# A change to a kernel

A Trainium2 kernel in Tile for eight cores. Each change is traced through the code before it is run; then its result is given, and at the end why.

## The inputs

From the reference program:

~~~python
D_MODEL = 1024
BATCH = 1
SEQ = 2048
DEPTH = 1
D_MIX = D_MODEL
D_A = D_MIX // 4
D_B = D_MIX // 4
D_C = D_MIX // 2
A_HEADS = 4
A_HEAD_DIM = D_A // A_HEADS
SGU_CHUNK = 128
CONV_WIDTH = 31
C_HEADS = 4
C_HEAD_DIM = D_C // C_HEADS
HGRN_CHUNK = 64
LN_EPS = 1e-5
DEEPNORM_ALPHA = (2 * DEPTH) ** 0.25
DEEPNORM_BETA = (8 * DEPTH) ** -0.25
SPLIT_SIZES = (D_A, D_A, D_A, D_B, D_B, D_B, D_C, D_C, D_C, D_C)
D_IN = 3 * D_A + 3 * D_B + 4 * D_C
kernel_name = "hybrid_sgu_conformer_hgrn2_deepnorm"
_first_inputs = setup_float32
_narrow_inputs = setup_float32
~~~

The reference program's inputs, by name, type and shape, before any split over the cores:

~~~text
x: bfloat16 [1, 2048, 1024]
w_in: bfloat16 [1, 1024, 3584]
sgu_ln_g: bfloat16 [1, 256]
sgu_ln_b: bfloat16 [1, 256]
sgu_w: bfloat16 [1, 4, 128, 128]
sgu_b: bfloat16 [1, 4, 128]
conv_w: bfloat16 [1, 31, 256]
conv_b: bfloat16 [1, 256]
conv_ln_g: bfloat16 [1, 256]
conv_ln_b: bfloat16 [1, 256]
hgrn_lb: bfloat16 [1, 512]
hgrn_norm_g: bfloat16 [1, 512]
w_out: bfloat16 [1, 1024, 1024]
post_ln_g: bfloat16 [1, 1024]
post_ln_b: bfloat16 [1, 1024]
~~~

## The kernel

This version passes the check below.

~~~python
import ml_dtypes
import numpy as np
import concourse.bass as bass
import concourse.tile as tile
from concourse import mybir
from concourse.libnrt import PhysicalAddress, get_dma_mask_from_physical
from concourse.replica_groups import logical_to_physical_core_id
F32 = mybir.dt.float32
BF = mybir.dt.bfloat16
U8 = mybir.dt.uint8
AF = mybir.ActivationFunctionType
ALU = mybir.AluOpType
ET = mybir.EngineType
ALPHA = 2.0 ** 0.25
EPS = 1e-5
GROUPS = [list(range(8))]
LEVELS = [1, 2, 4, 8, 16]
SEND_GROUPS = [[1], [4, 5], [2, 3, 6, 7]]
def input_shard_spec():
    return {}
def _consts():
    eye = np.eye(128, dtype=np.float32)
    m32 = np.zeros((128, 32), np.float32)
    m32[np.arange(128), np.arange(128) % 32] = 1.0
    f = np.concatenate([eye, np.triu(np.ones((128, 128), np.float32)), m32], axis=1).astype(ml_dtypes.bfloat16)
    m = np.zeros((128, len(LEVELS), 64), np.uint8)
    for li, h in enumerate(LEVELS):
        ts = [t for t in range(128) if (t // h) % 2 == 1]
        for j, t in enumerate(ts):
            lo = (t // (2 * h)) * 2 * h
            m[lo:lo + h, li, j] = 1
    mb = m.reshape(128, -1).view(ml_dtypes.bfloat16)
    return np.ascontiguousarray(np.concatenate([f, mb], axis=1))
def _route_to_rank0(arm, rank):
    base = arm.logical - arm.logical % 8
    dst = logical_to_physical_core_id(base, arm.node_id_4)
    src = logical_to_physical_core_id(base + rank, arm.node_id_4)
    return dst, get_dma_mask_from_physical(src, dst)
def kernel(tc, ins, outs):
    nc = tc.nc
    out = outs[0]
    x, w_in, w_out = ins["x"], ins["w_in"], ins["w_out"]
    v, s, g, te = nc.vector, nc.scalar, nc.gpsimd, nc.tensor
    NCST = 288 + len(LEVELS) * 32
    const_d = nc.inline_tensor(_consts(), name="const_c")
    with (
        tc.tile_pool(name="cst", bufs=1) as cst,
        tc.tile_pool(name="wts", bufs=1) as wts,
        tc.tile_pool(name="act", bufs=1) as act,
        tc.tile_pool(name="lvl", bufs=2) as lvl,
        tc.tile_pool(name="mp", bufs=3) as mp,
        tc.tile_pool(name="dr", bufs=1, space=bass.MemoryType.DRAM) as dr,
        tc.tile_pool(name="pj", bufs=2, space=bass.MemoryType.PSUM) as pj,
        tc.tile_pool(name="ps", bufs=2, space=bass.MemoryType.PSUM) as ps,
        tc.tile_pool(name="pz", bufs=1, space=bass.MemoryType.PSUM) as pz,
    ):
        kon = cst.tile([128, NCST], BF, name="kon")
        nc.scalar.dma_start(out=kon[:, 0:128], in_=const_d[:, 0:128])
        ident, caus, m32 = kon[:, 0:128], kon[:, 128:256], kon[:, 256:288]
        maskt = kon[:, 288:NCST].bitcast(U8).rearrange("p (l j) -> p l j", j=64)
        wg = {}
        win = w_in.rearrange("o (k p) e -> p (o k) e", p=128)
        wg["cf"] = wts.tile([128, 8, 512], BF, name="w_cf")
        nc.scalar.dma_start(out=wg["cf"][:, 0:4, 0:256], in_=win[:, 0:4, 2048:2304])
        s.preload_act_table_set("sigmoid_and_others")
        ones = cst.tile([128, 256], BF, name="ones")
        v.memset(ones[:], 1.0)
        xn = act.tile([128, 2, 1024], BF, name="xn")
        xh = act.tile([32, 1024], BF, name="xh")
        v.memset(xh[:].bitcast(F32), 0.0)
        cwr = cst.tile([64, 128], BF, name="cwr")
        v.memset(cwr[:].bitcast(F32), 0.0)
        vec = cst.tile([10, 128], BF, name="vec")
        for gi in range(8):
            na = 4 if gi < 7 else 3
            if gi % 2 == 0:
                eng = g
            else:
                eng = nc.scalar
            eng.dma_start(out=cwr[8 * gi:8 * gi + 8, 0:32 * na].rearrange("b (a c) -> b a c", c=32),
                          in_=ins["conv_w"][0, 4 * gi:4 * gi + na, :].rearrange("a (b c) -> b a c", c=32))
        g.dma_start(out=vec[0:2, :], in_=ins["conv_b"].rearrange("o (c p) -> (o c) p", p=128))
        g.dma_start(out=vec[2:4, :], in_=ins["conv_ln_g"].rearrange("o (c p) -> (o c) p", p=128))
        g.dma_start(out=vec[4:6, :], in_=ins["conv_ln_b"].rearrange("o (c p) -> (o c) p", p=128))
        g.dma_start(out=vec[6:10, :], in_=ins["hgrn_norm_g"].rearrange("o (c p) -> (o c) p", p=128))
        pid = nc.sync.partition_id()
        xrows = x.rearrange("b s d -> (b s) d")
        nc.sync.dma_start(out=xn[:, 0, :], in_=xrows[bass.ds(pid * 256, 128), :])
        nc.sync.dma_start(out=xn[:, 1, :], in_=xrows[bass.ds(pid * 256 + 128, 128), :])
        hoff = nc.sync.snap((pid + 7) % 8)
        def load_w(name, lo, n=512, parts=1, eng=nc.sync):
            t = wts.tile([128, 8, n], BF, name="w_" + name)
            m = n // parts
            for i in range(parts):
                eng.dma_start(out=t[:, :, i * m:(i + 1) * m], in_=win[:, :, lo + i * m:lo + (i + 1) * m])
            wg[name] = t
        one_n = cst.tile([128, 128], BF, name="one_n")
        v.memset(one_n[:], 1.0 / 128)
        one_c = cst.tile([128, 128], BF, name="one_c")
        v.memset(one_c[:], 1.0 / 256)
        epsc = cst.tile([128, 1], F32, name="epsc")
        v.memset(epsc[:], EPS)
        mhalf = cst.tile([128, 4], F32, name="mhalf")
        v.memset(mhalf[:], -0.5)
        sfx = act.tile([128, 4, 258], F32, name="sfx")
        v.memset(sfx[:, :, 256:258], 1.0)
        hb = act.tile([128, 2, 292], BF, name="hb")
        v.memset(hb[:, :, 288:292].bitcast(F32), 0.0)
        pre_s = act.tile([128, 8, 64], BF, name="pre_s")
        v.memset(pre_s[:, 0, :].bitcast(F32), 0.0)
        suf = act.tile([128, 4, 256], F32, name="suf")
        g.memset(suf[:], 1.0)
        xT = act.tile([128, 8, 288], BF, name="xT")
        fT = act.tile([128, 4, 256], F32, name="fT")
        pre = act.tile([128, 4, 256], BF, name="pre")
        kT = act.tile([128, 4, 256], BF, name="kT")
        qT = act.tile([128, 4, 256], BF, name="qT")
        kk = act.tile([128, 4, 256], BF, name="kk")
        qq = act.tile([128, 4, 256], BF, name="qq")
        V = act.tile([128, 2, 512], BF, name="V")
        P = act.tile([128, 8, 128], BF, name="P")
        P01 = act.tile([128, 4, 128], BF, name="P01")
        msg = act.tile([128, 8, 66], BF, name="msg")
        got = act.tile([128, 8, 66], BF, name="got")
        run = act.tile([128, 7, 64], F32, name="run")
        Sb = act.tile([128, 8, 64], BF, name="Sb")
        sg = act.tile([128, 2, 288], BF, name="sg")
        yT = act.tile([128, 8, 256], BF, name="yT")
        agT = act.tile([128, 2, 256], BF, name="agT")
        bgT = act.tile([128, 2, 256], BF, name="bgT")
        cgT = act.tile([128, 4, 256], BF, name="cgT")
        hs = act.tile([128, 8, 286], BF, name="hs")
        vg = act.tile([128, 2, 256], BF, name="vg")
        vn = act.tile([128, 2, 256], BF, name="vn")
        uT = act.tile([128, 2, 256], BF, name="uT")
        wT = cst.tile([128, 4, 128], BF, name="wT")
        vT = cst.tile([128, 10], F32, name="vT")
        vga = cst.tile([128, 4], F32, name="vga")
        cb = act.tile([128, 2, 256], BF, name="cb")
        cen = act.tile([128, 2, 256], BF, name="cen")
        every = [wts.tile([128, 8, 1024], BF, name=f"every{t}") for t in range(2)]
        own = pid == 0
        orow = out.rearrange("b (r t p) d -> p (b r) t d", r=8, t=2)
        hdr = dr.tile([256, 292], BF, name="hdr")
        def projT(name, b0, nb, off=32, n=256, pool=None, tag="pj"):
            p = (pool or pj).tile([128, nb, n], F32, tag=tag, name="p_" + name)
            for b in range(nb):
                for k in range(8):
                    te.matmul(p[:, b, :], lhsT=wg[name][:, k, (b0 + b) * 128:(b0 + b + 1) * 128],
                              rhs=xT[:, k, off:off + n], start=(k == 0), stop=(k == 7))
            return p
        def projN(name, t, lo, n):
            p = pj.tile([128, n], F32, tag="pj", name="pn_" + name)
            for k in range(8):
                te.matmul(p[:], lhsT=xT[:, k, 32 + t * 128:160 + t * 128], rhs=wg[name][:, k, lo:lo + n],
                          start=(k == 0), stop=(k == 7))
            return p
        with tc.collective(replica_groups=GROUPS, shared_outs=[got[:], Sb[:]] + [e[:, 1:8, :] for e in every], sems=14) as cc:
            with tc.manual_schedule():
                own_s = nc.scalar.snap(nc.scalar.partition_id()) == 0
                warm = pj.tile([128, 256], F32, tag="pj", name="p_warm")
                for _ in range(14):
                    te.matmul(warm[:], lhsT=ones[:, 0:128], rhs=ones[:], start=True, stop=True)
                nc.sync.dma_start(out=wg["cf"][:, 4:8, 0:256], in_=win[:, 4:8, 2048:2304])
                nc.sync.dma_start(out=wg["cf"][:, :, 256:512], in_=win[:, :, 2304:2560])
                nc.sync.dma_start(out=xh[:, :], in_=xrows[bass.ds(hoff * 256 + 224, 32), :], cond=(pid > 0))
                nc.sync.dma_start(out=kon[:, 128:NCST], in_=const_d[:, 128:NCST])
                load_w("cq", 1536, parts=2)
                load_w("bv", 768, parts=2)
                load_w("ci", 2560)
                load_w("auv", 0)
                load_w("ag", 512, 256)
                for t in range(2):
                    for half in range(2):
                        p = (pj if t == 0 else ps).tile([128, 4, 128], BF, tag="ps" if t else "pj", name="p_xt")
                        for k in range(4):
                            kx = half * 4 + k
                            te.transpose(p[:, k, :], xn[:, t, kx * 128:(kx + 1) * 128], ident)
                        v.tensor_copy(out=xT[:, half * 4:half * 4 + 4, 32 + t * 128:160 + t * 128], in_=p[:])
                T = {1: fT}
                def f_proj(hp):
                    if hp:
                        return projT("cf", hp * 2, 2)
                    p = pj.tile([128, 2, 256], F32, tag="pj", name="p_cf0")
                    for t in range(2):
                        for b in range(2):
                            for k in range(8):
                                te.matmul(p[:, b, t * 128:(t + 1) * 128], lhsT=wg["cf"][:, k, b * 128:(b + 1) * 128],
                                          rhs=xT[:, k, 32 + t * 128:160 + t * 128], start=(k == 0), stop=(k == 7))
                    return p
                def f_half(hp, p):
                    h2 = slice(hp * 2, hp * 2 + 2)
                    s.activation(out=fT[:, h2, :], in_=p[:], func=AF.Sigmoid)
                    s.activation(out=kT[:, h2, :], in_=p[:], func=AF.Sigmoid, scale=-1.0)
                    s.activation(out=pre[:, h2, :], in_=p[:], func=AF.Sigmoid)
                    for hd in range(hp * 2, hp * 2 + 2):
                        v.tensor_tensor_scan(out=sfx[:, hd, 0:256][:, ::-1], data0=fT[:, hd, ::-1], data1=ones[:],
                                             initial=1.0, op0=ALU.mult, op1=ALU.mult)
                    v.tensor_tensor(out=kk[:, h2, :], in0=kT[:, h2, :], in1=sfx[:, h2, 1:257], op=ALU.mult)
                p = f_proj(0)
                f_half(0, p)
                p1 = f_proj(1)
                pw = ps.tile([128, 64], BF, tag="ps", name="p_cw")
                te.transpose(pw[:], cwr[:], ident[0:64, 0:64])
                cwT = cst.tile([128, 64], BF, name="cwT")
                v.tensor_scalar(out=cwT[:], in0=pw[:], scalar1=0.5, scalar2=None, op0=ALU.mult)
                wst = cst.tile([128, 64, 32], BF, name="wst")
                g.tensor_tensor(out=wst[:], in0=m32.unsqueeze(1).broadcast_to([128, 64, 32]),
                                in1=cwT[:].unsqueeze(2).broadcast_to([128, 64, 32]), op=ALU.mult)
                f_half(1, p1)
                s.preload_act_table_set("silu_and_others")
                p = ps.tile([128, 8, 32], BF, tag="ps", name="p_xt")
                for k in range(8):
                    te.transpose(p[:, k, :], xh[:, k * 128:(k + 1) * 128], ident[0:32, 0:32])
                v.tensor_copy(out=xT[:, :, 0:32], in_=p[:])
                for l in range(1, 8):
                    tl = act.tile([128, 4, 256 >> l], F32 if l == 7 else BF, name=f"T{l}")
                    pv_ = T[1 << (l - 1)][:].rearrange("p h (b two) -> p h b two", two=2)
                    v.tensor_tensor(out=tl[:], in0=pv_[:, :, :, 0], in1=pv_[:, :, :, 1], op=ALU.mult)
                    T[1 << l] = tl
                for u in range(2):
                    v.tensor_copy(out=msg[:, u::2, 64:66].bitcast(F32), in_=sfx[:, :, 0:1])
                for hp in range(2):
                    p = projT("cq", hp * 2, 2)
                    s.activation(out=qT[:, hp * 2:hp * 2 + 2, :], in_=p[:], func=AF.Silu)
                Ms, pend = {}, {}
                def views(h):
                    return lambda ap: ap[:].rearrange("p n (b two h) -> p n b two h", two=2, h=h)
                def up(h):
                    bv, nb = views(h), 128 // h
                    M = mp.tile([128, 4, 256], BF, name="M")
                    Ms[h] = M
                    Mv, prev, sufv, qv, kv = bv(M), bv(pre), bv(suf), bv(qT), bv(kT)
                    if h == 1:
                        g.tensor_copy(out=Mv[:, :, :, 0, :], in_=kv[:, :, :, 0, :])
                        g.tensor_copy(out=sufv[:, :, :, 0, :], in_=prev[:, :, :, 1, :])
                    else:
                        g.tensor_tensor(out=Mv[:, :, :, 0, :], in0=kv[:, :, :, 0, :], in1=sufv[:, :, :, 0, :], op=ALU.mult)
                    v.tensor_tensor(out=Mv[:, :, :, 1, :], in0=qv[:, :, :, 1, :], in1=prev[:, :, :, 1, :], op=ALU.mult)
                    if h < 128:
                        Tv = T[h][:].rearrange("p n (b two) -> p n b two", two=2)
                        if h > 1:
                            g.tensor_tensor(out=sufv[:, :, :, 0, :], in0=sufv[:, :, :, 0, :],
                                            in1=Tv[:, :, :, 1].unsqueeze(3).broadcast_to([128, 4, nb, h]), op=ALU.mult)
                        v.tensor_tensor(out=prev[:, :, :, 1, :], in0=prev[:, :, :, 1, :],
                                        in1=Tv[:, :, :, 0].unsqueeze(3).broadcast_to([128, 4, nb, h]), op=ALU.mult)
                    else:
                        v.tensor_tensor(out=qq[:, :, 0:128], in0=qT[:, :, 0:128], in1=pre[:, :, 0:128], op=ALU.mult)
                def gram(h):
                    M = Ms[h]
                    if h < 32:
                        pm = ps.tile([128, 8, 64], F32, tag="ps", name="p_m")
                        for t in range(2):
                            for hd in range(4):
                                r = M[:, hd, t * 128:(t + 1) * 128].rearrange("p (b two h) -> p b two h", two=2, h=h)[:, :, 1, :]
                                te.matmul(pm[:, t * 4 + hd, :], lhsT=M[:, hd, t * 128:(t + 1) * 128], rhs=r, start=True, stop=True)
                    elif h < 128:
                        pm = ps.tile([128, 8, 64], F32, tag="ps", name="p_m")
                        for b in range(64 // h):
                            lo = 2 * h * b
                            for t in range(2):
                                for hd in range(4):
                                    te.matmul(pm[lo:lo + h, t * 4 + hd, 0:h], lhsT=M[:, hd, t * 128 + lo:t * 128 + lo + h],
                                              rhs=M[:, hd, t * 128 + lo + h:t * 128 + lo + 2 * h], start=True, stop=True, tile_position=(0, lo))
                    else:
                        pm = ps.tile([128, 4, 128], F32, tag="ps", name="p_m2")
                        for hd in range(4):
                            te.matmul(pm[:, hd, :], lhsT=M[:, hd, 0:128], rhs=M[:, hd, 128:256], start=True, stop=True)
                    pend[h] = pm
                def merge(h):
                    pm = pend[h]
                    if h < 32:
                        Pv = P[:].rearrange("p n (b two h) -> p n b two h", two=2, h=h)[:, :, :, 1, :]
                        mk = maskt[:, LEVELS.index(h), :].rearrange("p (b h) -> p b h", h=h).unsqueeze(1).broadcast_to([128, 8, 64 // h, h])
                        v.copy_predicated(out=Pv, mask=mk, data=pm[:].rearrange("p n (b h) -> p n b h", h=h))
                    elif h < 128:
                        for b in range(64 // h):
                            lo = 2 * h * b
                            s.copy(out=P[lo:lo + h, :, lo + h:lo + 2 * h], in_=pm[lo:lo + h, :, 0:h])
                    else:
                        s.copy(out=P01[:], in_=pm[:])
                        for hd in range(4):
                            s.activation(out=qq[:, hd, 128:256], in_=Ms[128][:, hd, 128:256], func=AF.Copy, scale=T[128][:, hd, 0:1])
                def diag(t):
                    pd = ps.tile([128, 4, 128], F32, tag="ps", name="p_d")
                    for h in range(4):
                        te.matmul(pd[:, h, :], lhsT=kT[:, h, t * 128:(t + 1) * 128], rhs=qT[:, h, t * 128:(t + 1) * 128], start=True, stop=True)
                    v.tensor_tensor(out=P[:, t * 4:t * 4 + 4, :], in0=pd[:], in1=ident.unsqueeze(1).broadcast_to([128, 4, 128]), op=ALU.mult)
                sgp = []
                def glu(c):
                    p = projT("bv", 2 + c, 1, off=0, n=288)
                    s.activation(out=sg[:, c, :], in_=p[:, 0, :], func=AF.Tanh, scale=0.5)
                def val(c):
                    sgp.append(projT("bv", c, 1, off=0, n=288, pool=pz, tag=f"z0{c}"))
                def hmul(c):
                    v.scalar_tensor_tensor(out=hb[:, c, 0:288], in0=sg[:, c, :], scalar=1.0, in1=sgp[c][:, 0, :], op0=ALU.add, op1=ALU.mult)
                def ci(t):
                    p = projN("ci", t, 0, 512)
                    s.copy(out=V[:, t, :], in_=p[:])
                def vgate(t):
                    p = projN("auv", t, 256, 256)
                    s.activation(out=vg[:, t, :], in_=p[:], func=AF.Gelu_apprx_tanh)
                glu(0)
                up(1)
                diag(0)
                diag(1)
                glu(1)
                gram(1)
                up(2)
                merge(1)
                val(0)
                gram(2)
                up(4)
                merge(2)
                val(1)
                hmul(0)
                gram(4)
                up(8)
                hmul(1)
                merge(4)
                load_w("bg", 1280, 256)
                load_w("cg", 3072)
                nc.sync.dma_start(out=hdr[:].rearrange("(c p) t -> p c t", p=128), in_=hb[:])
                sw = cst.tile([128, 4, 128], BF, name="sw")
                nc.sync.dma_start(out=sw[:], in_=ins["sgu_w"].rearrange("o h t s -> t (o h) s"))
                lng = cst.tile([128, 256], BF, name="lng")
                lnb = cst.tile([128, 256], BF, name="lnb")
                nc.sync.dma_start(out=lng[:], in_=ins["sgu_ln_g"].broadcast_to([128, 256]))
                nc.sync.dma_start(out=lnb[:], in_=ins["sgu_ln_b"].broadcast_to([128, 256]))
                for a in range(4):
                    nc.sync.dma_start(out=hs[32 * a:32 * a + 32, :, :], in_=hdr[:].rearrange("(b c) t -> c b t", c=32)[:, :, a:a + 286])
                bsb = cst.tile([128, 2, 128], BF, name="bsb")
                for h in range(4):
                    nc.sync.dma_start(out=bsb[64 * (h % 2):64 * (h % 2) + 64, h // 2, :],
                                      in_=ins["sgu_b"][0, h:h + 1, :].broadcast_to([64, 128]))
                ci(0)
                pk = pz.tile([128, 8, 128], BF, tag="z10", name="p_k")
                for hd in range(4):
                    for t in range(2):
                        te.transpose(pk[:, hd * 2 + t, :], kk[:, hd, t * 128:(t + 1) * 128], ident)
                kn = act.tile([128, 8, 128], BF, name="kn")
                s.copy(out=kn[:, 0:4, :], in_=pk[:, 0:4, :])
                s.copy(out=kn[:, 4:8, :], in_=pk[:, 4:8, :])
                gram(8)
                up(16)
                merge(8)
                ci(1)
                s.preload_act_table_set("gelu_apprx_tanh_and_others")
                gram(16)
                up(32)
                merge(16)
                vgate(0)
                pS = pz.tile([128, 4, 128], F32, tag="z11", name="p_S")
                for hd in range(4):
                    for t in range(2):
                        te.matmul(pS[:, hd, :], lhsT=kn[:, hd * 2 + t, :], rhs=V[:, t, hd * 128:(hd + 1) * 128], start=(t == 0), stop=(t == 1))
                s.copy(out=msg[:, :, 0:64], in_=pS[:].rearrange("p h (u v) -> p (h u) v", u=2))
                gram(32)
                merge(32)
                up(64)
                inc = cc.remote_dma_broadcast_einops(got[:], msg[:], remote_sem=cc.sems[0], rearrange="R P S F -> S P R F")
                cc.wait_inc(cc.sems[0], inc, acquire=[got[:]])
                wo = wts.tile([128, 8, 1024], BF, name="wo")
                wor = w_out.rearrange("o (k p) e -> p (o k) e", p=128)
                g.dma_start(out=wo[:, 0:4, :], in_=wor[:, 0:4, :])
                vgate(1)
                gram(64)
                merge(64)
                up(128)
                pv = pz.tile([128, 10], BF, tag="z10", name="p_v")
                te.transpose(pv[:], vec[:], ident[0:10, 0:10])
                v.tensor_copy(out=vT[:], in_=pv[:])
                v.tensor_scalar(out=vga[:], in0=vT[:, 6:10], scalar1=1.0 / ALPHA, scalar2=None, op0=ALU.mult)
                p = projT("auv", 0, 2)
                s.activation(out=uT[:], in_=p[:], func=AF.Gelu_apprx_tanh)
                s.preload_act_table_set("silu_and_others")
                mva = act.tile([128, 2, 2], F32, name="mva")
                for t in range(2):
                    st = act.tile([128, 6], F32, name=f"st{t}")
                    v.bn_stats(out=st[:], in_=vg[:, t, :])
                    v.bn_aggr(out=mva[:, t, :], in_=st[:])
                v.tensor_scalar(out=mva[:, :, 1], in0=mva[:, :, 1], scalar1=EPS, scalar2=None, op0=ALU.add)
                g.tensor_tensor(out=mva[:, :, 1], in0=mva[:, :, 1], in1=mhalf[:, 0:2], op=ALU.pow)
                v.tensor_copy(out=run[:, 0, :], in_=got[:, 0, 0:64])
                for j in range(1, 7):
                    v.scalar_tensor_tensor(out=run[:, j, :], in0=run[:, j - 1, :], scalar=got[:, j, 64:66].bitcast(F32),
                                           in1=got[:, j, 0:64], op0=ALU.mult, op1=ALU.add)
                v.tensor_copy(out=pre_s[:, 1:8, :], in_=run[:])
                inc = cc.remote_dma_broadcast_einops(Sb[:], pre_s[:], remote_sem=cc.sems[1], rearrange="R P S F -> S P R F")
                cc.wait_inc(cc.sems[1], inc, acquire=[Sb[:]])
                g.dma_start(out=wo[:, 4:8, :], in_=wor[:, 4:8, :])
                pg = cst.tile([128, 1024], BF, name="pg")
                pb = cst.tile([128, 1024], BF, name="pb")
                g.dma_start(out=pg[:], in_=ins["post_ln_g"].broadcast_to([128, 1024]))
                g.dma_start(out=pb[:], in_=ins["post_ln_b"].broadcast_to([128, 1024]))
                for t in range(2):
                    v.tensor_scalar(out=vn[:, t, :], in0=vg[:, t, :], scalar1=mva[:, t, 0:1], scalar2=mva[:, t, 1:2], op0=ALU.subtract, op1=ALU.mult)
                v.tensor_tensor(out=vn[:], in0=vn[:], in1=lng[:].unsqueeze(1).broadcast_to([128, 2, 256]), op=ALU.mult)
                v.tensor_tensor(out=vn[:], in0=vn[:], in1=lnb[:].unsqueeze(1).broadcast_to([128, 2, 256]), op=ALU.add)
                v.tensor_scalar(out=bsb[:], in0=bsb[:], scalar1=1.0 / ALPHA, scalar2=None, op0=ALU.mult)
                pc = pz.tile([128, 2, 256], F32, tag="z11", name="p_c")
                for c in range(2):
                    for gi in range(8):
                        for i in range(4):
                            cb_ = c * 4 + i
                            te.matmul(pc[32 * i:32 * i + 32, c, :], lhsT=wst[:, gi * 8 + cb_, :], rhs=hs[:, cb_, 2 + 4 * gi:258 + 4 * gi],
                                      start=(gi == 0), stop=(gi == 7), tile_position=(0, 32 * i))
                gram(128)
                for c in range(2):
                    s.activation(out=cb[:, c, :], in_=pc[:, c, :], func=AF.Identity, bias=vT[:, c:c + 1])
                pw = pz.tile([128, 4, 128], BF, tag="z10", name="p_w")
                for h in range(4):
                    te.transpose(pw[:, h, :], sw[:, h, :], ident)
                def gate_mm(name, t):
                    nb = wg[name].shape[2] // 128
                    p = pj.tile([128, nb, 128], F32, tag="pj", name=f"p_{name}{t}")
                    for b in range(nb):
                        for k in range(8):
                            te.matmul(p[:, b, :], lhsT=wg[name][:, k, b * 128:(b + 1) * 128],
                                      rhs=xT[:, k, 32 + t * 128:160 + t * 128], start=(k == 0), stop=(k == 7))
                    return p
                def gate_act(p, t, dst):
                    s.activation(out=dst[:, :, t * 128:(t + 1) * 128], in_=p[:], func=AF.Silu)
                def gate(name, t, dst):
                    gate_act(gate_mm(name, t), t, dst)
                def a_gate(t):
                    cs = slice(t * 128, (t + 1) * 128)
                    gate("ag", t, agT)
                    g.tensor_tensor(out=agT[:, :, cs], in0=agT[:, :, cs], in1=uT[:, :, cs], op=ALU.mult)
                pmx = {}
                def sgu_mm(t):
                    pm = pz.tile([128, 2, 128], F32, tag="z10", name="p_mx")
                    for pr in range(2):
                        for hh in range(2):
                            hd = pr * 2 + hh
                            te.matmul(pm[64 * hh:64 * hh + 64, pr, :], lhsT=vn[:, t, hd * 64:(hd + 1) * 64], rhs=wT[:, hd, :], start=True, stop=True)
                    pmx[t] = pm
                def y_a(t):
                    cs = slice(t * 128, (t + 1) * 128)
                    tmp = lvl.tile([128, 2, 128], BF, name="tmpa")
                    v.tensor_tensor(out=tmp[:], in0=pmx[t][:], in1=bsb[:], op=ALU.add)
                    v.tensor_tensor(out=yT[:, 0:2, cs], in0=tmp[:], in1=agT[:, :, cs], op=ALU.mult)
                Sv = Sb[:].rearrange("p (h u) v -> p h (u v)", u=2)
                po, osq, og, rsb, zp = {}, {}, {}, {}, {}
                def o_mm(t):
                    p = ps.tile([128, 4, 128], F32, tag="ps", name="p_o")
                    for hd in range(4):
                        vs = slice(hd * 128, (hd + 1) * 128)
                        te.matmul(p[:, hd, :], lhsT=V[:, 0, vs], rhs=(P01 if t else P)[:, hd, :], start=True, stop=False, skip_group_check=True)
                        if t:
                            te.matmul(p[:, hd, :], lhsT=V[:, 1, vs], rhs=P[:, 4 + hd, :], start=False, stop=False, skip_group_check=True)
                        te.matmul(p[:, hd, :], lhsT=Sv[:, hd, :], rhs=qq[:, hd, t * 128:(t + 1) * 128], start=False, stop=True, skip_group_check=True)
                    po[t] = p
                    osq[t] = lvl.tile([128, 4, 128], BF, name="osq")
                    s.activation(out=osq[t][:], in_=p[:], func=AF.Square)
                def o_ms(t):
                    pm = pz.tile([128, 4], F32, tag="z11", name="p_ms")
                    for hd in range(4):
                        te.matmul(pm[:, hd:hd + 1], lhsT=osq[t][:, hd, :], rhs=one_n[:, 0:1], start=True, stop=True)
                    ms = act.tile([128, 4], F32, name=f"ms{t}")
                    rsb[t] = act.tile([128, 4], BF, name=f"rsb{t}")
                    v.tensor_scalar(out=ms[:], in0=pm[:], scalar1=EPS, scalar2=None, op0=ALU.add)
                    g.tensor_tensor(out=rsb[t][:], in0=ms[:], in1=mhalf[:], op=ALU.pow)
                def o_gate(t):
                    cs = slice(t * 128, (t + 1) * 128)
                    og[t] = lvl.tile([128, 4, 128], BF, name="og")
                    for hd in range(4):
                        v.scalar_tensor_tensor(out=og[t][:, hd, :], in0=po[t][:, hd, :], scalar=vga[:, hd:hd + 1], in1=cgT[:, hd, cs], op0=ALU.mult, op1=ALU.mult)
                def o_out(t):
                    cs = slice(t * 128, (t + 1) * 128)
                    pr_ = pz.tile([128, 4, 128], F32, tag="z11", name="p_r")
                    for hd in range(4):
                        te.matmul(pr_[:, hd, :], lhsT=rsb[t][:, hd:hd + 1].broadcast_to([128, 128]), rhs=ident, start=True, stop=True)
                    v.tensor_tensor(out=yT[:, 4:8, cs], in0=og[t][:], in1=pr_[:], op=ALU.mult)
                def z_mm(t, ks, first=False, last=False):
                    for n in range(2):
                        if first:
                            zp[t, n] = (pz.tile([128, 512], F32, tag=f"z0{n}", name="p_z") if t == 0 else
                                        pj.tile([128, 512], F32, tag="pj", name="p_z"))
                        p = zp[t, n]
                        nq = 2 if last and n else 1
                        w = 512 // nq
                        for q in range(nq):
                            for k in ks:
                                te.matmul(p[:, q * w:(q + 1) * w], lhsT=yT[:, k, t * 128:(t + 1) * 128],
                                          rhs=wo[:, k, n * 512 + q * w:n * 512 + (q + 1) * w],
                                          start=(first and k == ks[0]), stop=(last and k == ks[-1]), skip_group_check=True)
                        if first:
                            for b in range(4):
                                te.matmul(p[:, b * 128:(b + 1) * 128], lhsT=xT[:, n * 4 + b, 32 + t * 128:160 + t * 128], rhs=ident,
                                          start=False, stop=False, skip_group_check=True)
                def norm(t, between=None):
                    st = act.tile([128, 4, 6], F32, name=f"fst{t}")
                    mv = act.tile([128, 2], F32, name=f"fmv{t}")
                    ve = act.tile([128, 3], F32, name=f"fve{t}")
                    for q in range(4):
                        v.bn_stats(out=st[:, q, :], in_=zp[t, q // 2][:, (q % 2) * 256:(q % 2 + 1) * 256])
                    v.bn_aggr(out=mv[:], in_=st[:].rearrange("p a b -> p (a b)"))
                    v.tensor_scalar(out=ve[:, 0:1], in0=mv[:, 1:2], scalar1=EPS / ALPHA ** 2, scalar2=None, op0=ALU.add)
                    g.tensor_tensor(out=ve[:, 1:2], in0=ve[:, 0:1], in1=mhalf[:, 0:1], op=ALU.pow)
                    h = [slice(0, 512), slice(512, 1024)]
                    o = [every[t][:, 0, h[n]] for n in range(2)]
                    v.scalar_tensor_tensor(out=o[0], in0=zp[t, 0][:], scalar=mv[:, 0:1], in1=pg[:, h[0]], op0=ALU.subtract, op1=ALU.mult)
                    v.scalar_tensor_tensor(out=ve[:, 2:3], in0=mv[:, 0:1], scalar=-1.0, in1=ve[:, 1:2], op0=ALU.mult, op1=ALU.mult)
                    for q in (2, 3):
                        s.activation(out=every[t][:, 0, q * 256:q * 256 + 256], in_=zp[t, 1][:, q * 256 - 512:q * 256 - 256],
                                     func=AF.Identity, scale=ve[:, 1:2], bias=ve[:, 2:3])
                    v.scalar_tensor_tensor(out=o[0], in0=o[0], scalar=ve[:, 1:2], in1=pb[:, h[0]], op0=ALU.mult, op1=ALU.add)
                    if between:
                        between()
                    for q in (2, 3):
                        e, hq = every[t][:, 0, q * 256:q * 256 + 256], slice(q * 256, q * 256 + 256)
                        v.tensor_tensor(out=e, in0=e, in1=pg[:, hq], op=ALU.mult)
                        v.tensor_tensor(out=e, in0=e, in1=pb[:, hq], op=ALU.add)
                def send(pi):
                    t, lo, hi = pieces[pi]
                    for arm in tc.SwitchCoreId([ET.Pool], n=256):
                        r_ = arm.logical % 8
                        if r_ == 0:
                            if pi == 0:
                                cc.wait_entry_barrier(synchronizes=[e[:, 1:8, :] for e in every])
                            for gi, grp in enumerate(SEND_GROUPS):
                                n = sum(bin(_route_to_rank0(arm, q)[1]).count("1") for q in grp)
                                cc.wait_inc(cc.sems[2 + 3 * pi + gi], n, acquire=[every[t][:, q, lo:hi] for q in grp])
                            continue
                        dst, mask = _route_to_rank0(arm, r_)
                        pa = PhysicalAddress.from_phys(dst, node_id=arm.node_id_4)
                        gi = [r_ in grp for grp in SEND_GROUPS].index(True)
                        cc.remote_dma(every[t][:, r_, lo:hi], every[t][:, 0, lo:hi], remote_sem=cc.sems[2 + 3 * pi + gi],
                                      pid=pa.pnc, routing_id=pa.rid, dma_engine_mask=mask)
                pieces = [(t, lo, lo + 512) for t in range(2) for lo in (0, 512)]
                def y_b(t):
                    cs = slice(t * 128, (t + 1) * 128)
                    v.scalar_tensor_tensor(out=yT[:, 2:4, cs], in0=bgT[:, :, cs], scalar=1.0 / ALPHA, in1=cb[:, :, cs], op0=ALU.mult, op1=ALU.mult)
                a_gate(0)
                pm = pz.tile([128, 256], F32, tag="z00", name="p_mean")
                for c in range(2):
                    te.matmul(pm[:], lhsT=one_c[:], rhs=cb[:, c, :], start=(c == 0), stop=(c == 1))
                v.tensor_tensor(out=cen[:], in0=cb[:], in1=pm[:].unsqueeze(1).broadcast_to([128, 2, 256]), op=ALU.subtract)
                v.scalar_tensor_tensor(out=wT[:], in0=pw[:], scalar=1.0 / ALPHA, in1=caus.unsqueeze(1).broadcast_to([128, 4, 128]), op0=ALU.mult, op1=ALU.mult)
                csq = act.tile([128, 2, 256], BF, name="csq")
                s.activation(out=csq[:], in_=cen[:], func=AF.Square)
                gate("bg", 0, bgT)
                o_mm(0)
                sgu_mm(0)
                pvr = pz.tile([128, 2], F32, tag="z01", name="p_var")
                for t in range(2):
                    for c in range(2):
                        te.matmul(pvr[:, t:t + 1], lhsT=csq[:, c, t * 128:(t + 1) * 128], rhs=one_c[:, 0:1], start=(c == 0), stop=(c == 1))
                bve = act.tile([128, 2], F32, name="bve")
                brs = act.tile([128, 2], BF, name="brs")
                v.tensor_scalar(out=bve[:], in0=pvr[:], scalar1=EPS, scalar2=None, op0=ALU.add)
                g.tensor_tensor(out=brs[:], in0=bve[:], in1=mhalf[:, 0:2], op=ALU.pow)
                y_a(0)
                a_gate(1)
                merge(128)
                o_ms(0)
                prb = pz.tile([128, 256], F32, tag="z10", name="p_rb")
                for t in range(2):
                    te.matmul(prb[:, t * 128:(t + 1) * 128], lhsT=brs[:, t:t + 1].broadcast_to([128, 128]), rhs=ident, start=True, stop=True)
                v.tensor_tensor(out=cen[:], in0=cen[:], in1=prb[:].unsqueeze(1).broadcast_to([128, 2, 256]), op=ALU.mult)
                for c in range(2):
                    s.activation(out=cb[:, c, :], in_=cen[:, c, :], func=AF.Silu, scale=vT[:, 2 + c:3 + c], bias=vT[:, 4 + c:5 + c])
                gate("cg", 0, cgT)
                y_b(0)
                o_gate(0)
                z_mm(0, [0, 1], first=True)
                o_out(0)
                o_mm(1)
                sgu_mm(1)
                z_mm(0, [2, 3])
                o_ms(1)
                y_a(1)
                z_mm(0, [4, 5, 6, 7], last=True)
                gate("bg", 1, bgT)
                pcg = gate_mm("cg", 1)
                norm(0, between=lambda: y_b(1))
                gate_act(pcg, 1, cgT)
                for pi in range(2):
                    send(pi)
                o_gate(1)
                z_mm(1, [0, 1], first=True)
                o_out(1)
                z_mm(1, [2, 3])
                z_mm(1, [4, 5, 6, 7], last=True)
                norm(1)
                for pi in range(2, 4):
                    send(pi)
        ov = out.rearrange("o (a c b t p) d -> p (o a) c b t d", a=2, c=2, b=2, t=2)
        srcs = [(0, 0, 0, 1), (0, 0, 1, 1), (1, 0, 0, 2), (0, 1, 0, 2), (1, 1, 0, 2)]
        first = [(si, pi) for si in range(2) for pi in range(2)]
        rest = [(si, pi) for pi in range(2) for si in range(2, 5)]
        for eng, o_, lst in ((nc.sync, own, [(si, 0, pi) for si, pi in first + rest] + [(si, 1, 0) for si in range(5)]),
                             (nc.scalar, own_s, [(si, 1, 1) for si in range(5)])):
            for si, t, pi in lst:
                a, c, b, n = srcs[si]
                _, lo, hi = pieces[2 * t + pi]
                q = 4 * a + 2 * c + b
                eng.dma_start(out=ov[:, a, c, b:b + n, t, lo:hi], in_=every[t][:, q:q + n, lo:hi], cond=o_)
~~~

## The check

Each version is built for the chip and then run in the instruction-level simulator with its race detector on. The run must end, and the outputs must be finite and agree with the reference within bounds. A version can fail by a data race, a semaphore race, a deadlock, NaN or inf, wrong values, a read of memory that it has not written, or a refusal by the build. The simulator fills memory that was never written with NaN and refuses most reads of bytes that still belong to an earlier tile. Tile gives a tile its slot at its first write; tiles of one tag take their slots in the order in which the code first writes them, while other ready work may be reordered; a deadlock over slots is found when the kernel is built.

## Change 1, to the kernel above

~~~diff
--- before.py
+++ after.py
@@ -15,7 +15,7 @@
 EPS = 1e-5
 GROUPS = [list(range(8))]
 LEVELS = [1, 2, 4, 8, 16]
-SEND_GROUPS = [[1], [4, 5], [2, 3, 6, 7]]
+SEND_GROUPS = [[[1], [4, 5], [2, 3, 6, 7]], [[1], [4, 5], [2, 6], [3, 7]]]
 def input_shard_spec():
     return {}
 def _consts():
@@ -149,13 +149,13 @@
                     te.matmul(p[:, b, :], lhsT=wg[name][:, k, (b0 + b) * 128:(b0 + b + 1) * 128],
                               rhs=xT[:, k, off:off + n], start=(k == 0), stop=(k == 7))
             return p
-        def projN(name, t, lo, n):
-            p = pj.tile([128, n], F32, tag="pj", name="pn_" + name)
+        def projN(name, t, lo, n, pool=None, tag="pj"):
+            p = (pool or pj).tile([128, n], F32, tag=tag, name="pn_" + name)
             for k in range(8):
                 te.matmul(p[:], lhsT=xT[:, k, 32 + t * 128:160 + t * 128], rhs=wg[name][:, k, lo:lo + n],
                           start=(k == 0), stop=(k == 7))
             return p
-        with tc.collective(replica_groups=GROUPS, shared_outs=[got[:], Sb[:]] + [e[:, 1:8, :] for e in every], sems=14) as cc:
+        with tc.collective(replica_groups=GROUPS, shared_outs=[got[:], Sb[:]] + [e[:, 1:8, :] for e in every], sems=16) as cc:
             with tc.manual_schedule():
                 own_s = nc.scalar.snap(nc.scalar.partition_id()) == 0
                 warm = pj.tile([128, 256], F32, tag="pj", name="p_warm")
@@ -291,12 +291,18 @@
                     p = projT("bv", 2 + c, 1, off=0, n=288)
                     s.activation(out=sg[:, c, :], in_=p[:, 0, :], func=AF.Tanh, scale=0.5)
                 def val(c):
-                    sgp.append(projT("bv", c, 1, off=0, n=288, pool=pz, tag=f"z0{c}"))
+                    sgp.append(projT("bv", c, 1, off=0, n=288))
                 def hmul(c):
                     v.scalar_tensor_tensor(out=hb[:, c, 0:288], in0=sg[:, c, :], scalar=1.0, in1=sgp[c][:, 0, :], op0=ALU.add, op1=ALU.mult)
                 def ci(t):
-                    p = projN("ci", t, 0, 512)
+                    p = projN("ci", t, 0, 512, pool=pz, tag=f"z0{t}")
                     s.copy(out=V[:, t, :], in_=p[:])
+                zp = {}
+                def z_res(t):
+                    for n in range(2):
+                        pool, tag = (pz, f"z0{n}") if t == 0 else (ps, "ps") if n == 0 else (pz, "z11")
+                        zp[t, n] = pool.tile([128, 512], F32, tag=tag, name="p_z")
+                        s.copy(out=zp[t, n][:], in_=xn[:, t, n * 512:(n + 1) * 512])
                 def vgate(t):
                     p = projN("auv", t, 256, 256)
                     s.activation(out=vg[:, t, :], in_=p[:], func=AF.Gelu_apprx_tanh)
@@ -366,6 +372,7 @@
                 vgate(1)
                 gram(64)
                 merge(64)
+                z_res(0)
                 up(128)
                 pv = pz.tile([128, 10], BF, tag="z10", name="p_v")
                 te.transpose(pv[:], vec[:], ident[0:10, 0:10])
@@ -441,12 +448,12 @@
                     v.tensor_tensor(out=tmp[:], in0=pmx[t][:], in1=bsb[:], op=ALU.add)
                     v.tensor_tensor(out=yT[:, 0:2, cs], in0=tmp[:], in1=agT[:, :, cs], op=ALU.mult)
                 Sv = Sb[:].rearrange("p (h u) v -> p h (u v)", u=2)
-                po, osq, og, rsb, zp = {}, {}, {}, {}, {}
+                po, osq, og, rsb = {}, {}, {}, {}
                 def o_mm(t):
                     p = ps.tile([128, 4, 128], F32, tag="ps", name="p_o")
                     for hd in range(4):
                         vs = slice(hd * 128, (hd + 1) * 128)
-                        te.matmul(p[:, hd, :], lhsT=V[:, 0, vs], rhs=(P01 if t else P)[:, hd, :], start=True, stop=False, skip_group_check=True)
+                        te.matmul(p[:, hd, :], lhsT=V[:, 0, vs], rhs=(P01 if t else P)[:, hd, :], start=(hd == 0), stop=False, skip_group_check=True)
                         if t:
                             te.matmul(p[:, hd, :], lhsT=V[:, 1, vs], rhs=P[:, 4 + hd, :], start=False, stop=False, skip_group_check=True)
                         te.matmul(p[:, hd, :], lhsT=Sv[:, hd, :], rhs=qq[:, hd, t * 128:(t + 1) * 128], start=False, stop=True, skip_group_check=True)
@@ -454,7 +461,7 @@
                     osq[t] = lvl.tile([128, 4, 128], BF, name="osq")
                     s.activation(out=osq[t][:], in_=p[:], func=AF.Square)
                 def o_ms(t):
-                    pm = pz.tile([128, 4], F32, tag="z11", name="p_ms")
+                    pm = pz.tile([128, 4], F32, tag="z10", name="p_ms")
                     for hd in range(4):
                         te.matmul(pm[:, hd:hd + 1], lhsT=osq[t][:, hd, :], rhs=one_n[:, 0:1], start=True, stop=True)
                     ms = act.tile([128, 4], F32, name=f"ms{t}")
@@ -468,15 +475,12 @@
                         v.scalar_tensor_tensor(out=og[t][:, hd, :], in0=po[t][:, hd, :], scalar=vga[:, hd:hd + 1], in1=cgT[:, hd, cs], op0=ALU.mult, op1=ALU.mult)
                 def o_out(t):
                     cs = slice(t * 128, (t + 1) * 128)
-                    pr_ = pz.tile([128, 4, 128], F32, tag="z11", name="p_r")
+                    pr_ = pz.tile([128, 4, 128], F32, tag="z10" if t else "z11", name="p_r")
                     for hd in range(4):
-                        te.matmul(pr_[:, hd, :], lhsT=rsb[t][:, hd:hd + 1].broadcast_to([128, 128]), rhs=ident, start=True, stop=True)
+                        te.matmul(pr_[:, hd, :], lhsT=rsb[t][:, hd:hd + 1].broadcast_to([128, 128]), rhs=ident, start=(hd == 0), stop=True, skip_group_check=True)
                     v.tensor_tensor(out=yT[:, 4:8, cs], in0=og[t][:], in1=pr_[:], op=ALU.mult)
-                def z_mm(t, ks, first=False, last=False):
+                def z_mm(t, ks, last=False):
                     for n in range(2):
-                        if first:
-                            zp[t, n] = (pz.tile([128, 512], F32, tag=f"z0{n}", name="p_z") if t == 0 else
-                                        pj.tile([128, 512], F32, tag="pj", name="p_z"))
                         p = zp[t, n]
                         nq = 2 if last and n else 1
                         w = 512 // nq
@@ -484,11 +488,7 @@
                             for k in ks:
                                 te.matmul(p[:, q * w:(q + 1) * w], lhsT=yT[:, k, t * 128:(t + 1) * 128],
                                           rhs=wo[:, k, n * 512 + q * w:n * 512 + (q + 1) * w],
-                                          start=(first and k == ks[0]), stop=(last and k == ks[-1]), skip_group_check=True)
-                        if first:
-                            for b in range(4):
-                                te.matmul(p[:, b * 128:(b + 1) * 128], lhsT=xT[:, n * 4 + b, 32 + t * 128:160 + t * 128], rhs=ident,
-                                          start=False, stop=False, skip_group_check=True)
+                                          start=False, stop=(last and k == ks[-1]), skip_group_check=True)
                 def norm(t, between=None):
                     st = act.tile([128, 4, 6], F32, name=f"fst{t}")
                     mv = act.tile([128, 2], F32, name=f"fmv{t}")
@@ -519,21 +519,22 @@
                         if r_ == 0:
                             if pi == 0:
                                 cc.wait_entry_barrier(synchronizes=[e[:, 1:8, :] for e in every])
-                            for gi, grp in enumerate(SEND_GROUPS):
+                            for gi, grp in enumerate(SEND_GROUPS[t]):
                                 n = sum(bin(_route_to_rank0(arm, q)[1]).count("1") for q in grp)
-                                cc.wait_inc(cc.sems[2 + 3 * pi + gi], n, acquire=[every[t][:, q, lo:hi] for q in grp])
+                                cc.wait_inc(cc.sems[sem0[pi] + gi], n, acquire=[every[t][:, q, lo:hi] for q in grp])
                             continue
                         dst, mask = _route_to_rank0(arm, r_)
                         pa = PhysicalAddress.from_phys(dst, node_id=arm.node_id_4)
-                        gi = [r_ in grp for grp in SEND_GROUPS].index(True)
-                        cc.remote_dma(every[t][:, r_, lo:hi], every[t][:, 0, lo:hi], remote_sem=cc.sems[2 + 3 * pi + gi],
+                        gi = [r_ in grp for grp in SEND_GROUPS[t]].index(True)
+                        cc.remote_dma(every[t][:, r_, lo:hi], every[t][:, 0, lo:hi], remote_sem=cc.sems[sem0[pi] + gi],
                                       pid=pa.pnc, routing_id=pa.rid, dma_engine_mask=mask)
+                sem0 = [2, 5, 8, 12]
                 pieces = [(t, lo, lo + 512) for t in range(2) for lo in (0, 512)]
                 def y_b(t):
                     cs = slice(t * 128, (t + 1) * 128)
                     v.scalar_tensor_tensor(out=yT[:, 2:4, cs], in0=bgT[:, :, cs], scalar=1.0 / ALPHA, in1=cb[:, :, cs], op0=ALU.mult, op1=ALU.mult)
                 a_gate(0)
-                pm = pz.tile([128, 256], F32, tag="z00", name="p_mean")
+                pm = pz.tile([128, 256], F32, tag="z11", name="p_mean")
                 for c in range(2):
                     te.matmul(pm[:], lhsT=one_c[:], rhs=cb[:, c, :], start=(c == 0), stop=(c == 1))
                 v.tensor_tensor(out=cen[:], in0=cb[:], in1=pm[:].unsqueeze(1).broadcast_to([128, 2, 256]), op=ALU.subtract)
@@ -543,7 +544,7 @@
                 gate("bg", 0, bgT)
                 o_mm(0)
                 sgu_mm(0)
-                pvr = pz.tile([128, 2], F32, tag="z01", name="p_var")
+                pvr = pz.tile([128, 2], F32, tag="z11", name="p_var")
                 for t in range(2):
                     for c in range(2):
                         te.matmul(pvr[:, t:t + 1], lhsT=csq[:, c, t * 128:(t + 1) * 128], rhs=one_c[:, 0:1], start=(c == 0), stop=(c == 1))
@@ -564,11 +565,12 @@
                 gate("cg", 0, cgT)
                 y_b(0)
                 o_gate(0)
-                z_mm(0, [0, 1], first=True)
+                z_mm(0, [0, 1])
                 o_out(0)
                 o_mm(1)
                 sgu_mm(1)
                 z_mm(0, [2, 3])
+                z_res(1)
                 o_ms(1)
                 y_a(1)
                 z_mm(0, [4, 5, 6, 7], last=True)
@@ -579,7 +581,7 @@
                 for pi in range(2):
                     send(pi)
                 o_gate(1)
-                z_mm(1, [0, 1], first=True)
+                z_mm(1, [0, 1])
                 o_out(1)
                 z_mm(1, [2, 3])
                 z_mm(1, [4, 5, 6, 7], last=True)
@@ -587,13 +589,12 @@
                 for pi in range(2, 4):
                     send(pi)
         ov = out.rearrange("o (a c b t p) d -> p (o a) c b t d", a=2, c=2, b=2, t=2)
-        srcs = [(0, 0, 0, 1), (0, 0, 1, 1), (1, 0, 0, 2), (0, 1, 0, 2), (1, 1, 0, 2)]
-        first = [(si, pi) for si in range(2) for pi in range(2)]
-        rest = [(si, pi) for pi in range(2) for si in range(2, 5)]
-        for eng, o_, lst in ((nc.sync, own, [(si, 0, pi) for si, pi in first + rest] + [(si, 1, 0) for si in range(5)]),
-                             (nc.scalar, own_s, [(si, 1, 1) for si in range(5)])):
-            for si, t, pi in lst:
-                a, c, b, n = srcs[si]
+        own_, r1, g45, g23, g67, g26, g37 = [(0, 0, slice(0, 1)), (0, 0, slice(1, 2)), (1, 0, slice(0, 2)), (0, 1, slice(0, 2)),
+                                             (1, 1, slice(0, 2)), (slice(0, 2), 1, 0), (slice(0, 2), 1, 1)]
+        t0 = [(src, 0, pi) for src in (own_, r1) for pi in range(2)] + [(src, 0, pi) for pi in range(2) for src in (g45, g23, g67)]
+        t1 = [[(src, 1, pi) for src in (own_, r1, g45, g26, g37)] for pi in range(2)]
+        for eng, o_, lst in ((nc.sync, own, t0 + t1[0]), (nc.scalar, own_s, t1[1])):
+            for (a, c, b), t, pi in lst:
                 _, lo, hi = pieces[2 * t + pi]
-                q = 4 * a + 2 * c + b
-                eng.dma_start(out=ov[:, a, c, b:b + n, t, lo:hi], in_=every[t][:, q:q + n, lo:hi], cond=o_)
+                ev = every[t][:].rearrange("p (a c b) d -> p a c b d", a=2, c=2)
+                eng.dma_start(out=ov[:, a, c, b, t, lo:hi], in_=ev[:, a, c, b, lo:hi], cond=o_)
~~~

### Trace

1. The diff, hunk by hunk.
- `SEND_GROUPS` becomes one list per t: three groups for t=0, four for t=1.
- `projN` takes a pool and a tag; `sems=14` becomes 16.
- `val` moves from z00/z01 to pj; `ci(t)` moves from pj to z00/z01.
- New `z_res(t)`: ScalarE copies `xn` into `zp`. t=0 uses z00 and z01; t=1 uses one ps slot and z11.
- `z_res(0)` is called after `merge(64)`, `z_res(1)` after `z_mm(0, [2, 3])`.
- `o_mm` and `o_out` use `start=(hd == 0)`; `z_mm` loses `first` and the identity matmuls, and all its matmuls have `start=False`.
- `p_ms` moves z11 to z10; `p_r` is z11 for t=0 and z10 for t=1; `p_mean` and `p_var` move to z11.
- `send` uses `sem0 = [2, 5, 8, 12]`; the final stores are re-indexed.

2. Semaphores. Pieces 0 and 1 use 2–4 and 5–7; pieces 2 and 3 use 8–11 and 12–15. That is 16 in all, numbered 0–15, with 0 and 1 kept by the broadcasts. Sender and receiver both index `SEND_GROUPS[t]` and `sem0[pi] + gi`. Each of ranks 1–7 occurs once per list, so each wait counts exactly its own group's increments. No two pieces share a semaphore.

3. Stores. `ov` orders rows as a, c, b, t, p, so the source core is q = 4a+2c+b. `g26 = (slice(0, 2), 1, 0)` gives q = 2 and 6; `g37` gives 3 and 7. Both sides have shape [128, 2, 512]. For t=0, `g45`, `g23` and `g67` give the former pairs. Together the five t=1 entries cover 0; 1; 4,5; 2,6; 3,7, so every row is stored.

4. Do the start-less `z_mm` matmuls add to the ScalarE seed, or overwrite it? The Trainium skill's PSUM page says ScalarE writes leave the written-bits alone, and a matmul without the first flag adds only where the bit is set. So the bank's previous matmuls decide.
- z00 and z01: the last matmuls are `ci(0)` and `ci(1)`, 512 columns each, first k with start. All bits are set on 128 partitions. `p_mean` and `p_var` no longer come between.
- z11 before `zp[1, 1]`: `p_S`, `p_c`, `p_mean`, `p_var`, `p_r` of t=0. In `p_r` only hd=0 clears, then hd=1–3 overwrite and set their own 128 columns: all 512 set.
- ps before `zp[1, 0]`: the tiles are p_m2 (`gram(128)`), `p_o` of t=0, `p_o` of t=1. `po[1]` is still to be read by `o_gate(1)`, so the free slot is that of `po[0]`, whose last reader is `o_gate(0)`. Its matmuls now clear only at hd=0, so all 512 columns are set.
The seeds survive, and x is added once, as the removed identity matmuls did.

5. Are the changed `o_mm` sums right? At hd=1 the bits of columns 128–255 were cleared by hd=0's start, so `V[:, 0]` overwrites, and the later matmuls on those columns add. The same holds for hd=2 and 3, and in `o_out`. The values are right.

6. New operands. `s.copy` reads bf16 SBUF and writes fp32 PSUM, a 4-byte write, which ScalarE may do. `xn` was loaded in full by two DMAs and read by the transposes long before. `zp` is created before `z_res` is called, and `sem0` before the first `send`.

7. pj with `val`: `glu(1)`'s tile is freed by the Tanh; `val(0)` and `val(1)` then hold both slots. `hmul(0)` and `hmul(1)` read them before `vgate(0)` asks for the next one. No cycle there.

8. Single-slot tag z00/z01: `ci`'s tile is read by `s.copy` into V, then `p_z` until `norm(0)`; nothing else asks. z11: each tile's reader (`msg`, `cb`, `cen`, `bve`, the `yT[:, 4:8]` product) precedes the next tile in code. `zp[1, 1]` stays until `norm(1)`, and `p_r` of t=1 is in z10.

9. Tag z10, one slot, in order of first write: `p_k`, `p_v`, `p_w`, `p_mx`(0), `p_ms`(0), `p_rb`, `p_mx`(1), `p_ms`(1), `p_r`(1). For t=0, `y_a(0)` reads `pmx[0]` before `o_ms(0)`, and `ms0` is computed before `p_rb`. For t=1 the code reads `sgu_mm(1)`, `z_mm(0, [2, 3])`, `z_res(1)`, `o_ms(1)`, `y_a(1)`. Is `p_mx`(1) free when `o_ms(1)` writes `p_ms`(1)?

10. Its only reader is `in0=pmx[t][:]` in `y_a(1)`, which comes after `o_ms(1)`. So the matmul `pm[:, hd:hd + 1]` on TensorE must wait for `y_a(1)`'s first VectorE instruction. Ahead of that one on VectorE stands `v.tensor_scalar(out=ms[:], in0=pm[:], ...)` from `o_ms(1)`, which needs that very matmul. With the instructions in code order this is a cycle: matmul waits for `y_a(1)`, `y_a(1)` is behind `ms`, `ms` waits for the matmul. In the old code `p_ms` was in z11, so no such wait existed.

11. Can reordering break the cycle? `y_a(1)` needs `pmx[1]`, `bsb` and `agT`, all ready, so a scheduler free to move ready work could place it before `ms`. But the whole body stands under `with tc.manual_schedule():`, and the code is hand-interleaved per engine: `gate_mm` is split from `gate_act`, and `norm` takes a `between` callback. That points to the written order being kept. The definition of `manual_schedule` is not printed, so some doubt stays.

12. Weighing. Written-bits, semaphores and store indices close on steps 2–5. The one open fault is the z10 cycle at `o_ms(1)`, certain on every run if code order holds and absent only if VectorE work is moved. The forecast is a deadlock over slot z10, found by the build.

Verdict before the run: it deadlocks (chance of passing: 32 in 100).

### Result

The version deadlocked.

~~~text
concourse.bass_interp.DeadlockException: Deadlock detected!
Tile p_ms_968 (needed by I-969, InstMatmult from kernel.py::466) is waiting for a slot of tag 'z10' of pool 'pz' (bufs=1); all of that tag's slots are held by p_mx_955.
If the tiles on a line above must be live at the same time, raise bufs= for their tag or give some of them another tag.
Core 0, ins I-970, InstMatmult from kernel.py::466 deadlocked waiting for instruction I-969, InstMatmult from kernel.py::466 to start in instruction I-970
Core 0, ins I-971, InstMatmult from kernel.py::466 deadlocked waiting for instruction I-969, InstMatmult from kernel.py::466 to start in instruction I-971
Core 0, ins I-975, InstTensorScalarPtr from kernel.py::469 deadlocked waiting for instruction I-972, InstMatmult from kernel.py::466 to complete in instruction I-975
Core 0, ins I-975, InstTensorScalarPtr from kernel.py::469 deadlocked waiting for instruction I-969, InstMatmult from kernel.py::466 to complete in instruction I-975
Core 0, ins I-975, InstTensorScalarPtr from kernel.py::469 deadlocked waiting for instruction I-970, InstMatmult from /opt
~~~

## Trying a fix

Step 10 found this: the `p_ms` matmul (I-969, line 466) needs the only `z10` slot, held by `p_mx_955`, while `ms` (I-975, line 469) stands before its reader `y_a(1)`. The new tag of `p_ms` set it off; calling `y_a(1)` first frees the slot.

~~~diff
--- before.py
+++ after.py
@@ -572,6 +572,6 @@
                 z_mm(0, [2, 3])
                 z_res(1)
+                y_a(1)
                 o_ms(1)
-                y_a(1)
                 z_mm(0, [4, 5, 6, 7], last=True)
                 gate("bg", 1, bgT)
~~~

`y_a(1)` needs only `sgu_mm(1)`, `bsb` and `agT`, all issued earlier, so its VectorE read ends `p_mx` before `p_ms` asks for z10. The t=0 order is already this one. No tile or semaphore is added, and the z11 and ps queues close in code order. The remaining risk is a fault that the deadlock hid: the ScalarE seeds under start-less matmuls, or the re-indexed stores. Steps 2 to 5 hold there, so a pass is likely. Chance of passing: 86 in 100.

The patched version passed the check.

The patch cures the fault: the patched version passed, though not run on a chip, and the pass also covers the seeds, semaphore numbers and stores. It does not prove each hunk alone. The phrase "before `p_ms` asks for z10" is too strong: TensorE may reach that matmul early and wait for the read in `y_a(1)`. On VectorE `ms` now follows `y_a(1)`, and no hunk of the change is taken back.

## Why change 1 failed

The rule comes from the check's text and the message: a tile gets its slot at its first write, and with `bufs=1` the last reader of the earlier tile must be able to finish without anything that waits for the new writer. Before the change, `p_ms` was in z11, so `o_ms(1)` could run ahead of `y_a(1)` without waiting for the `p_mx` slot.

On a chip. The build stops while the instructions are being ordered, so no program exists and nothing reaches a chip.

The trace in hindsight. The forecast was right, and steps 9 and 10 decided it. The result settles the doubt of step 11: the build did not move `y_a(1)` forward to free the slot. That step rested partly on a guess, because the definition of `manual_schedule` is not printed.

One list in step 4 is loose: "the tiles are p_m2 (`gram(128)`), `p_o` of t=0, `p_o` of t=1" gives only the last three ps tiles before `zp[1, 0]`, though many precede them. The slot it derives, that of `po[0]`, is still right. The patched version keeps the seeding, semaphore and store changes that steps 2 to 6 accepted, and it passed.

To carry over. When a tile is moved to a one-slot tag, list that tag's tiles in the order of first write. Check that each one's last reader stands, on its own engine, ahead of anything that waits for the next tile's writer, and that it needs no result, directly or through another engine, that waits for that writer.
